# A change to a kernel

A Trainium2 kernel in raw Bass. Each change is traced through the code before it is run; then its result is given, and at the end why.

## The inputs

From the reference program:

~~~python
D_MODEL = 1024
BATCH = 1
SEQ = 256
DEPTH = 2
DEC_BATCH = 8
DEC_SEQ = 8
PAST_LEN = 256
PAGE_SIZE = 128
MIX_WIDTH = D_MODEL
N_MIXERS = 4
GROUP_WIDTH = MIX_WIDTH // N_MIXERS
HEAD_DIM = 64
ATT_HEADS = GROUP_WIDTH // HEAD_DIM
MOBA_BLOCK = 256
MOBA_TOP_K = 3
QUERY_BLOCK = 128
POOL_WINDOWS = (2, 4, 8, 16)
POOL_GROUP = GROUP_WIDTH // len(POOL_WINDOWS)
POOL_HIST = max(POOL_WINDOWS) - 1
CONV_WIDTH = 31
CONV_HIST = CONV_WIDTH - 1
GMLP_CHUNK = 128
GMLP_HEADS = 4
GMLP_HEAD_DIM = GROUP_WIDTH // GMLP_HEADS
IN_COLS = 3 * GROUP_WIDTH + GROUP_WIDTH + 2 * GROUP_WIDTH + 2 * GROUP_WIDTH
FFN_DIM = ((8 * D_MODEL // 3 + 127) // 128) * 128
RMS_EPS = 1e-6
LN_EPS = 1e-5
kernel_name = 'hymba_moba_pool_conv_gmlp_step'
~~~

The reference program's inputs, by name, type and shape:

~~~text
x_prompt: float32 [1, 256, 1024]
x_sample: float32 [8, 8, 1024]
cache_k: float32 [2, 20, 128, 4, 64]
cache_v: float32 [2, 20, 128, 4, 64]
state_pool: float32 [2, 8, 15, 256]
state_conv: float32 [2, 8, 30, 256]
page_table: int32 [8, 2]
ffn1_norm: float32 [2, 1024]
ffn1_w_gate: float32 [2, 1024, 2816]
ffn1_w_up: float32 [2, 1024, 2816]
ffn1_w_down: float32 [2, 2816, 1024]
mix_norm: float32 [2, 1024]
w_in: float32 [2, 1024, 2048]
q_norm: float32 [2, 64]
k_norm: float32 [2, 64]
pool_w: float32 [2, 4, 64, 64]
pool_scale: float32 [2, 256]
conv_w: float32 [2, 31, 256]
conv_b: float32 [2, 256]
conv_ln_g: float32 [2, 256]
conv_ln_b: float32 [2, 256]
conv_pw: float32 [2, 256, 256]
gate_norm: float32 [2, 256]
spatial_w: float32 [2, 4, 128, 128]
spatial_b: float32 [2, 4, 128]
w_out: float32 [2, 1024, 1024]
ffn2_norm: float32 [2, 1024]
ffn2_w_gate: float32 [2, 1024, 2816]
ffn2_w_up: float32 [2, 1024, 2816]
ffn2_w_down: float32 [2, 2816, 1024]
~~~

## The kernel

This version passes the check below. Parts that the changes do not touch are left out, as marked.

~~~python
from contextlib import ExitStack
import concourse.bass as bass
from concourse import mybir
F32 = mybir.dt.float32
F32R = mybir.dt.float32r
I32 = mybir.dt.int32
ALU = mybir.AluOpType
ACT = mybir.ActivationFunctionType
AX = mybir.AxisListType
P = 128
DEPTH, D_MODEL, FFN = 2, 1024, 2816
SEQ, DEC_B, DEC_T = 256, 8, 8
NS = DEC_B * DEC_T
TOK = SEQ + NS
PAST, PAGE = 256, 128
PAGES = PAST // PAGE
HEADS, HEAD = 4, 64
KEYS = PAST + DEC_T
POOL_HIST, CONV_W, CONV_HIST = 15, 31, 30
RMS_EPS, LN_EPS = 1e-6, 1e-5
SCALE = HEAD ** -0.5
DT = D_MODEL // P
FT = FFN // P
GT = 2
IT_G, IT_D, IT_I, IT_O = FT // 2, DT, 4, 2
BASE_G1 = 0
BASE_D1 = BASE_G1 + IT_G
BASE_I = BASE_D1 + IT_D
BASE_O = BASE_I + IT_I
BASE_G2 = BASE_O + IT_O
BASE_D2 = BASE_G2 + IT_G
ITS = BASE_D2 + IT_D
# ... lines 33 to 39 left out
T_I = T_D1 + DT
T_O = T_I + 16
T_G2 = T_O + DT
T_D2 = T_G2 + 4 * IT_G
TILES = T_D2 + DT
V_QG, V_KG, V_PS, V_CB, V_LG, V_LB, V_GG, V_CW = 0, 1, 2, 4, 6, 8, 10, 12
NV = V_CW + CONV_W * GT
CONSTS = (("ones", P), ("ident", P), ("dist", 3 * P), ("alibi", KEYS), ("newm", 2 * NS), ("bmask", NS),
          ("e8", NS), ("gsel", GT * P), ("tril", P), ("hsum", 4 * 8), ("hrep", 4 * P),
          ("first", GT * (POOL_HIST + 1)), ("window", GT))
NC_ = sum(n for _, n in CONSTS)
SMALLS = 8
STATES = 11
class Signal:
    def __init__(self, sem, per_layer, head=0):
        self.sem, self.per, self.head = sem, per_layer, head
    def at(self, layer, k):
        return layer * self.per + (k + self.head)
def hybrid_decoder(nc, xT, w8, w11, gains, vecs, consts, pool_w, conv_pw, sp_wT, sp_b,
# ... lines 59 to 61 left out
    with ctx:
# ... lines 63 to 94 left out
        vec = sb("vec", [P, DEPTH * NV])
# ... lines 96 to 102 left out
        conv_in = sb("conv_in", [P, GT, CONV_HIST + SEQ + DEC_B * (CONV_HIST + DEC_T)])
        pool_in = sb("pool_in", [P, GT, POOL_HIST + SEQ + DEC_B * (POOL_HIST + DEC_T)])
        conv_y = sb("conv_y", [P, GT, TOK])
# ... lines 106 to 112 left out
        prob = sb("prob", [P, HEADS, 3 * P])
# ... lines 114 to 116 left out
        qk = sb("qk", [P, 4, TOK], at=ffn_region)
# ... lines 118 to 138 left out
        qk_root = tmp[0:8, 2, :]
# ... lines 140 to 144 left out
        at, views = 0, {}
# ... lines 146 to 149 left out
        bank = [ctx.enter_context(nc.psum_tensor(f"bank{i}", [P, 512], F32)) for i in range(8)]
        def sig(name, per_layer, head=0):
            return Signal(ctx.enter_context(nc.semaphore(name)), per_layer, head)
# ... lines 153 to 180 left out
        glu_ok = sig("glu_ok", 4)
        taps = sig("taps", 2 * CONV_W)
        batch_taps = sig("batch_taps", 2 * (CONV_HIST - DEC_T + 1))
        late_taps = sig("late_taps", 2 * DEC_T)
        qk_sq = sig("qk_sq", 4)
        qk_sum = sig("qk_sum", 1)
        qk_rt = sig("qk_rt", 1)
        qk_inv = sig("qk_inv", 1)
        qk_rep = sig("qk_rep", 4)
        qk_ok = sig("qk_ok", 4)
        pads = sig("pads", 6)
        sp_ok = sig("sp_ok", 4)
        sp_rep = sig("sp_rep", 1)
        v_tr = sig("v_tr", 2)
        v_copied = sig("v_copied", 2)
        p_scores = sig("p_scores", 4)
        p_biased = sig("p_biased", 4)
        p_max = sig("p_max", 3)
        p_exp = sig("p_exp", 8)
        p_norm = sig("p_norm", 3)
        p_tr = sig("p_tr", 4)
        p_copied = sig("p_copied", 4)
        p_att = sig("p_att", 2)
        p_att_hi = sig("p_att_hi", 2)
        s_scores = sig("s_scores", 2)
        s_biased = sig("s_biased", 2)
        s_max = sig("s_max", 2)
        s_exp = sig("s_exp", 2)
        s_norm = sig("s_norm", 3)
        s_tr = sig("s_tr", 2)
        s_copied = sig("s_copied", 4)
        s_out = sig("s_out", 2)
# ... lines 213 to 224 left out
        gm_ok = sig("gm_ok", 2)
        gm_hi = sig("gm_hi", 2)
        pool_step = sig("pool_step", 12)
        pool_mm = sig("pool_mm", 2)
        pool_hi = sig("pool_hi", 2)
        cv_mean = sig("cv_mean", 1)
        cv_cent = sig("cv_cent", 2)
        cv_sq = sig("cv_sq", 2)
        cv_var = sig("cv_var", 1)
        cv_rt = sig("cv_rt", 1)
        cv_ln = sig("cv_ln", 3)
        cv_act = sig("cv_act", 2)
        cv_pw = sig("cv_pw", 2)
        cv_hi = sig("cv_hi", 2)
        mix_ok = sig("mix_ok", 9)
        P_TR_BANK = (4, 5, 6, 0)
        MIX_ORDER = ((6, 3), (7, 4), (2, 5), (3, 6), (4, 7), (5, 8), (0, 9), (1, 9))
        def split_tokens(ap2d, width, hist):
            prompt = ap2d[:, 0:hist + SEQ]
            rows = ap2d[:, hist + SEQ:hist + SEQ + DEC_B * width].rearrange("p (b t) -> p b t", b=DEC_B)
            return prompt, rows
        def batch(ap2d):
            return ap2d.rearrange("p (b t) -> p b t", b=DEC_B)
        def hold(engine, sem, value):
            engine.wait_ge(sem, value)
            engine.sem_inc(passed.sem, 1)
        block = ctx.enter_context(nc.Block())
        @block.sync
        def _(sp):
            sp.dma_start(gain[:, :], gains).then_inc(gain_in.sem, 16)
            for n in range(2):
                half = slice(n * DT // 2, (n + 1) * DT // 2)
                sp.dma_start(x[:, half, :], xT[:, half, :]).then_inc(x_in[n].sem, 16)
            def load_slot(L, base, i, j, weights, row, halves):
                sp.wait_ge(split.sem, L * split.per + (base + i) * 4 + j + 1)
                first, count = halves[j]
                src = weights[bass.ds(row, 1), j % 2, :, first * P:(first + count) * P].rearrange("a p n -> (a p) n")
                sp.dma_start(raw[:, j, 0:count * P], src).then_inc(raw_in[j].sem, 16)
            def load(L, base, i, weights, row, halves):
                for j in range(4):
                    load_slot(L, base, i, j, weights, row, halves)
# ... lines 266 to 278 left out
            def load_past(L, b):
                one = bass.ds(L, 1)
                for n in range(PAGES):
                    page = sp.value_load(page_row[0:1, bass.ds(b * PAGES + n, 1)],
                                         min_val=0, max_val=cache_v.shape[1] - 1)
                    at_page = bass.ds(page, 1)
                    sp.dma_start(k_all[:, :, bass.ds(b, 1), n * PAGE:(n + 1) * PAGE].rearrange("p c b t -> p c (b t)"),
                                 cache_kT[one, at_page, :, :, :].rearrange("l a p c t -> (l a p) c t")).then_inc(kv_in.sem, 16)
                    sp.dma_start(v_past[:, bass.ds(b * PAGES + n, 1), :].rearrange("p b t -> p (b t)"),
                                 cache_v[one, at_page, :, :].rearrange("l a p n -> (l a p) n")).then_inc(kv_in.sem, 16)
            def store_states(L):
                layer = bass.ds(L, 1)
                sp.wait_ge(mix_ok.sem, mix_ok.at(L, mix_ok.per))
                sp.dma_start(kT[layer, :, :, :].rearrange("l c p t -> p (l c) t"), qk[:, 1:4:2, :]).then_inc(states_out.sem, 16)
                sp.dma_start(vT[layer, :, :, :].rearrange("l c p t -> p (l c) t"), z_v[:, :, :]).then_inc(states_out.sem, 16)
                sp.dma_start(poolT[layer, :, :, :].rearrange("l c p t -> p (l c) t"), pool_in[:, :, SEQ:SEQ + POOL_HIST]).then_inc(states_out.sem, 16)
                sp.dma_start(convT[layer, :, :, :].rearrange("l c p t -> p (l c) t"), conv_in[:, :, SEQ:SEQ + CONV_HIST]).then_inc(states_out.sem, 16)
                sp.dma_start(gateT[layer, :, :, :].rearrange("l c p t -> p (l c) t"), z_w[:, :, SEQ:TOK]).then_inc(states_out.sem, 16)
                for c in range(GT):
# ... lines 298 to 333 left out
        def _(pool):
            pool.sem_inc(split.sem, 4)
            def split_iteration(L, base, i, halves):
                for j in range(4):
                    count = halves[j][1]
                    pool.wait_ge(split_hi.sem, L * split_hi.per + (base + i) * 4 + j + 1)
                    pool.tensor_tensor(w_lo[:, j, 0:count * P], raw[:, j, 0:count * P],
                                       w_hi[:, j, 0:count * P].bitcast(F32), ALU.subtract).then_inc(split.sem, 1)
            def late_history_taps(L):
                pool.wait_ge(qk_ok.sem, qk_ok.at(L, 4))
                pool.wait_ge(glu_ok.sem, glu_ok.at(L, 4))
                hold(pool, batch_taps.sem, batch_taps.at(L, batch_taps.per))
# ... lines 346 to 348 left out
                for n in range(DEC_T):
# ... lines 350 to 355 left out
                    pool.wait_ge(late_taps.sem, late_taps.at(L, 2 * n + 1))
                    pool.tensor_tensor(sums, sums, products, ALU.add).then_inc(late_taps.sem, 1)
            def window_sums(L):
                width = POOL_HIST + SEQ + DEC_B * (POOL_HIST + DEC_T)
                pool.wait_ge(taken.sem, taken.at(L, T_I + 11))
                pool.wait_ge(small_in.sem, small_in.at(L, 16 * SMALLS))
                steps = [0]
                def done(ins):
                    ins.then_inc(pool_step.sem, 1)
                    steps[0] += 1
                    hold(pool, pool_step.sem, pool_step.at(L, steps[0]))
                def add(dst, src, lanes, c, shift, lead):
                    done(pool.tensor_tensor(dst[lanes, c, lead:width], src[lanes, c, lead:width],
                                            src[lanes, c, lead - shift:width - shift], ALU.add))
# ... lines 370 to 416 left out
        def _(pe):
            pe.sem_inc(slots.sem, 4)
            def use_slot(L, base, i, j, out, k_tiles, in_hi, in_lo, first, last, before_k=None):
                pe.wait_ge(split.sem, L * split.per + (base + i) * 4 + (j + 1 + split.head))
                for n, k in enumerate(k_tiles):
                    if before_k:
                        before_k(n, k)
                    hi, lo = w_hi[:, j, n * P:(n + 1) * P], w_lo[:, j, n * P:(n + 1) * P]
                    pe.matmul(out, hi, in_hi[:, k, :], start=first and n == 0, stop=False)
                    pe.matmul(out, hi, in_lo[:, k, :], start=False, stop=False)
                    end = n == len(k_tiles) - 1
                    mm = pe.matmul(out, lo, in_hi[:, k, :], start=False, stop=last and end)
                mm.then_inc(slots.sem, 1)
            def bank_free(L, tile):
                pe.wait_ge(taken.sem, L * taken.per + tile + 1)
            def sum_squares(L, n):
                pe.wait_ge(consts_in.sem, 48)
                pe.wait_ge(summed.sem, L * summed.per + (n + 1) * (DT + 1))
                pe.matmul(bank[6][:, 0:TOK], views["ones"], sumsq[:, :], start=True, stop=True).then_inc(norm_sum.sem, 1)
            def column(L, base, tile0, norm, i, j, first=False):
                bank_free(L, i * 4 + (tile0 + j))
                ready = (lambda n, k: pe.wait_ge(xg_lo_ok.sem, L * xg_lo_ok.per + norm * DT + k + 1)) if first and j == 0 else None
                use_slot(L, base, i, j, bank[j][:, 0:TOK], range(8), xg_hi, xg_lo, True, True, ready)
                if first and j == 0:
                    sum_squares(L, norm)
            def columns(L, base, tile0, norm, i, first=False):
                for j in range(4):
                    column(L, base, tile0, norm, i, j, first)
            def down(L, base, tile0, ffn):
                with pe.Fori(0, IT_D // 2) as i2:
                    for e in range(2):
                        i = i2 * 2 + e
                        pe.wait_ge(taken.sem, L * taken.per + i + (tile0 - 2 + 1 + 4))
                        for j, ks in enumerate((range(0, 6), range(11, 17), range(6, 11), range(17, 22))):
                            pe.wait_ge(h_lo_ok.sem, h_lo_ok.at(L, ffn * FT + ks[-1] + 1))
                            use_slot(L, base, i, j, bank[4 + e][:, 0:TOK], ks, h_hi, h_lo, j == 0, j == 3)
            def gate_up(L, base, tile0, norm):
                columns(L, base, tile0, norm, 0, first=True)
                with pe.Fori(1, IT_G) as i:
                    columns(L, base, tile0, norm, i)
            def qk_sums(L):
                pe.wait_ge(qk_sq.sem, qk_sq.at(L, 4))
                hsum = views["hsum"].rearrange("p (t n) -> p t n", t=4)
                for t in range(4):
                    mm = pe.matmul(bank[4][0:8, 0:TOK], hsum[:, t, :], qk_square[:, t, :], start=t == 0, stop=t == 3)
                mm.then_inc(qk_sum.sem, 1)
            def qk_spread(L):
                pe.wait_ge(qk_inv.sem, qk_inv.at(L, 1))
                hrep = views["hrep"].rearrange("p (t n) -> p t n", t=4)
                for t in range(4):
                    pe.matmul(bank[4 + t][:, 0:TOK], hrep[0:8, t, :], qk_root, start=True, stop=True).then_inc(qk_rep.sem, 1)
            def prompt_scores(L):
                pe.wait_ge(qk_ok.sem, qk_ok.at(L, 4))
                for h in range(HEADS):
                    c, lanes = h // 2, slice(64 * (h % 2), 64 * (h % 2) + 64)
                    for t in range(2):
                        mm = pe.matmul(bank[4 + h][:, t * P:t * P + (t + 1) * P], qk[lanes, 2 * c, t * P:(t + 1) * P],
                                       qk[lanes, 2 * c + 1, 0:(t + 1) * P], start=True, stop=True)
                    mm.then_inc(p_scores.sem, 1)
            def value_rows(L):
                pe.wait_ge(taken.sem, taken.at(L, T_O))
                for c in range(GT):
                    for t in range(2):
                        mm = pe.transpose(bank[3][:, t * 2 * P + c * P:t * 2 * P + (c + 1) * P], z_v[:, c, t * P:(t + 1) * P], ident)
                mm.then_inc(v_tr.sem, 1)
                pe.wait_ge(sp_ok.sem, sp_ok.at(L, 3))
                pe.matmul(bank[1][0:NS, 256:288].rearrange("p (g t) -> p g t", g=HEADS), views["e8"][0:8, :],
                          w_sp[0:8, :, 0:DEC_T], start=True, stop=True).then_inc(sp_rep.sem, 1)
                for c in range(GT):
                    mm = pe.transpose(bank[1][0:NS, c * P:(c + 1) * P], z_v[:, c, SEQ:TOK], ident)
                mm.then_inc(v_tr.sem, 1)
            def batch_scores(L):
                pe.wait_ge(pads.sem, pads.at(L, 6))
                pe.wait_ge(kv_in.sem, kv_in.at(L, kv_in.per))
                for g in range(2):
                    pe.wait_ge(p_biased.sem, p_biased.at(L, g + 1))
                    for b4 in range(4):
                        b = 4 * g + b4
                        for c in range(GT):
                            mm = pe.matmul(bank[4 + g][32 * b4:32 * b4 + 32, 0:KEYS], q_pad[:, c, b, :], k_all[:, c, b, :],
                                           start=c == 0, stop=c == 1)
                    mm.then_inc(s_scores.sem, 1)
            def gate_square_sum(L):
                pe.wait_ge(gm_sq_ok.sem, gm_sq_ok.at(L, 2))
                pe.wait_ge(p_biased.sem, p_biased.at(L, 3))
                for c in range(GT):
                    mm = pe.matmul(bank[6][:, 0:TOK], views["ones"], gm_sq[:, c, :], start=c == 0, stop=c == 1)
                mm.then_inc(gm_sum.sem, 1)
            def conv_mean(L):
                pe.wait_ge(taps.sem, taps.at(L, taps.per))
                pe.wait_ge(late_taps.sem, late_taps.at(L, late_taps.per))
                pe.wait_ge(p_biased.sem, p_biased.at(L, 4))
                for c in range(GT):
                    mm = pe.matmul(bank[7][:, 0:TOK], views["ones"], conv_y[:, c, :], start=c == 0, stop=c == 1)
                mm.then_inc(cv_mean.sem, 1)
            def conv_variance(L):
                pe.wait_ge(cv_sq.sem, cv_sq.at(L, 2))
                for c in range(GT):
                    mm = pe.matmul(bank[7][:, 0:TOK], views["ones"], conv_sq[:, c, :], start=c == 0, stop=c == 1)
                mm.then_inc(cv_var.sem, 1)
            def prompt_attention_transposes(L):
                pe.wait_ge(p_norm.sem, p_norm.at(L, 3))
                pe.wait_ge(s_biased.sem, s_biased.at(L, 2))
                pe.wait_ge(gm_rt.sem, gm_rt.at(L, 1))
                for h in range(HEADS):
                    for n in range(3):
                        mm = pe.transpose(bank[P_TR_BANK[h]][:, n * P:(n + 1) * P], prob[:, h, n * P:(n + 1) * P], ident)
                    mm.then_inc(p_tr.sem, 1)
            def gate_value_rows(L):
                pe.wait_ge(p_copied.sem, p_copied.at(L, 3))
                pe.wait_ge(gm_v.sem, gm_v.at(L, 3))
                for c in range(GT):
                    for t in range(2):
                        mm = pe.transpose(bank[2][:, t * 2 * P + c * P:t * 2 * P + (c + 1) * P], z_w[:, c, t * P:(t + 1) * P], ident)
                mm.then_inc(gm_tr.sem, 1)
                for c in range(GT):
                    mm = pe.transpose(bank[6][0:NS, c * P:(c + 1) * P], z_w[:, c, SEQ:TOK], ident)
                mm.then_inc(gm_tr.sem, 1)
            def prompt_attention(L):
                pe.wait_ge(p_copied.sem, p_copied.at(L, 4))
                pe.wait_ge(v_copied.sem, v_copied.at(L, 1))
                for c in range(GT):
                    for h2 in range(2):
                        h, lanes = 2 * c + h2, slice(64 * h2, 64 * h2 + 64)
                        for t in range(2):
                            for kt in range(t + 1):
                                mm = pe.matmul(bank[4 + c][lanes, t * P:(t + 1) * P], v_tok[:, kt, h * 64:(h + 1) * 64],
                                               prob_t[:, h, (t + kt) * P:(t + kt + 1) * P], start=kt == 0, stop=kt == t)
                    mm.then_inc(p_att.sem, 1)
# ... lines 546 to 561 left out
            def batch_probabilities(L):
                pe.wait_ge(s_norm.sem, s_norm.at(L, 3))
                pe.wait_ge(gm_copied.sem, gm_copied.at(L, 2))
                pe.wait_ge(cv_rt.sem, cv_rt.at(L, 1))
                for g in range(2):
                    for n in range(PAGES):
                        pe.transpose(bank[6 + g][:, n * P:(n + 1) * P], prob_s[:, g, n * P:(n + 1) * P], ident)
                    pe.transpose(bank[6 + g][0:NS, PAST:PAST + P], prob_new[:, g, :, :].rearrange("p b t -> p (b t)"),
                                 ident).then_inc(s_tr.sem, 1)
            def batch_attention(L):
                for g in range(2):
                    pe.wait_ge(s_copied.sem, s_copied.at(L, 2 * g + 2))
                    pe.matmul(bank[2 + g][:, 0:GT * P], prob_nt[:, g, :], v_tok_s[:, :], start=True, stop=False, skip_group_check=True)
                    for b4 in range(4):
                        for n in range(PAGES):
                            mm = pe.matmul(bank[2 + g][32 * b4:32 * b4 + 32, 0:GT * P],
                                           prob_st[:, g, n * P + 32 * b4:n * P + 32 * b4 + 32],
                                           v_past[:, (4 * g + b4) * PAGES + n, :], start=False,
                                           stop=b4 == 3 and n == PAGES - 1, skip_group_check=True)
                    mm.then_inc(s_out.sem, 1)
            def batch_attention_transposes(L):
                pe.wait_ge(s_out_ok.sem, s_out_ok.at(L, 2))
                for c in range(GT):
                    for g in range(2):
                        mm = pe.transpose(bank[6][:, (2 * c + g) * P:(2 * c + g + 1) * P], out_s[:, g, c * P:(c + 1) * P], ident)
                mm.then_inc(s_out_tr.sem, 1)
            def pool_map(L):
                pe.wait_ge(s_out_ok.sem, s_out_ok.at(L, 2))
                pe.wait_ge(pool_step.sem, pool_step.at(L, pool_step.per))
                for c in range(GT):
                    pe.matmul(bank[(7, 3)[c]][:, 0:TOK], w_pool[:, c, :], pool_m[:, c, :], start=True, stop=True).then_inc(pool_mm.sem, 1)
            def conv_map(L):
                pe.wait_ge(mix_ok.sem, mix_ok.at(L, 2))
                pe.wait_ge(cv_act.sem, cv_act.at(L, 2))
                for m in range(GT):
                    for c in range(GT):
                        mm = pe.matmul(bank[4 + m][:, 0:TOK], w_pw[:, c, m * P:(m + 1) * P], conv_y[:, c, :], start=c == 0, stop=c == 1)
                    mm.then_inc(cv_pw.sem, 1)
            with pe.Fori(0, DEPTH) as L:
# ... lines 601 to 630 left out
                with pe.Fori(0, IT_O) as i:
                    for j in range(4):
                        bank_free(L, i * 4 + (T_O + j))
                        counts = dict(MIX_ORDER)
                        ready = (lambda n, k: pe.wait_ge(mix_ok.sem, mix_ok.at(L, counts[k]))) if j == 0 else None
                        use_slot(L, BASE_O, i, j, bank[j][:, 0:TOK], [k for k, _ in MIX_ORDER], mix_hi, mix_lo, True, True, ready)
                gate_up(L, BASE_G2, T_G2, 2)
                down(L, BASE_D2, T_D2, 1)
        @block.scalar
        def _(act):
            act.sem_inc(states_out.sem, 16)
            def root_of_norm(L, n):
                act.wait_ge(norm_sum.sem, norm_sum.at(L, n + 1))
                act.activation(root[:, :], bank[6][:, 0:TOK], ACT.Sqrt, bias=eps_rms, scale=1.0 / D_MODEL).then_inc(norm_root.sem, 1)
            def round_input(gain_col, d):
                act.activation(xg_hi[:, bass.ds(d, 1), :].rearrange("p a t -> p (a t)"), x[:, bass.ds(d, 1), :].rearrange("p a t -> p (a t)"),
                               ACT.Identity, scale=gain[:, bass.ds(gain_col, 1)]).then_inc(xg_hi_ok.sem, 1)
            def norm_input(gain_col, d, e, sum_count):
                round_input(gain_col, d)
                hold(act, summed.sem, sum_count)
                act.activation(square[:, e, :], x[:, bass.ds(d, 1), :].rearrange("p a t -> p (a t)"), ACT.Square).then_inc(squared.sem, 1)
            def round_slot(L, base, i, j, halves):
                count = halves[j][1]
                act.wait_ge(raw_in[j].sem, L * raw_in[j].per + (base + i) * 16 + 16)
                act.wait_ge(slots.sem, L * slots.per + (base + i) * 4 + j + 1)
                act.activation(w_hi[:, j, 0:count * P], raw[:, j, 0:count * P], ACT.Copy).then_inc(split_hi.sem, 1)
            def silu(L, i, m, tile0):
                act.wait_ge(taken.sem, L * taken.per + i * 4 + (tile0 + 2 * m + 1 + taken.head))
                act.activation(tmp[:, 2 + m, :], tmp[:, m, :], ACT.Silu).then_inc(silu_ok.sem, 1)
            def round_h(L, i, m, ffn):
                hold(act, h_ok.sem, L * h_ok.per + i * 2 + (ffn * FT + m + 1))
                act.activation(h_hi[:, bass.ds(i * 2 + m, 1), :].rearrange("p a t -> p (a t)"), tmp[:, 6 + m, :],
                               ACT.Copy).then_inc(h_hi_ok.sem, 1)
            def gate_up(L, base, tile0, ffn):
                def step(i, base_next, i_next, halves):
                    for m in range(2):
                        round_slot(L, base_next, i_next, 2 * m, halves)
                        silu(L, i, m, tile0)
                        round_slot(L, base_next, i_next, 2 * m + 1, halves)
                        round_h(L, i, m, ffn)
                act.preload_act_table(ACT.Silu)
                with act.Fori(0, IT_G - 1) as i:
                    step(i, base, i + 1, HALVES8)
                step(IT_G - 1, base + IT_G, 0, HALVES11)
            def norm_tile(L, tile0, norm, d, e):
                hold(act, taken.sem, L * taken.per + d + (tile0 + 1 + taken.head))
                norm_input(L * (3 * DT) + d + norm * DT, d, e, L * summed.per + d + norm * (DT + 1))
            def down(L, base, tile0, norm, last):
                def step(i, e):
                    for j in range(4):
                        round_slot(L, base, i + 1, j, HALVES11)
                    norm_tile(L, tile0, norm, i, e)
# ... lines 683 to 706 left out
            with act.Fori(0, DEPTH) as L:
# ... lines 708 to 711 left out
                def sigmoid(c):
                    act.wait_ge(taken.sem, taken.at(L, T_I + 2 * c + 2))
                    act.activation(z_g[:, c, :], z_g[:, c, :], ACT.Sigmoid).then_inc(glu_sig.sem, 1)
# ... lines 715 to 726 left out
                act.wait_ge(qk_sum.sem, qk_sum.at(L, 1))
                act.activation(qk_root, bank[4][0:8, 0:TOK], ACT.Sqrt, bias=eps_rms[0:8, :], scale=1.0 / HEAD).then_inc(qk_rt.sem, 1)
                round_slot(L, BASE_I, 3, 2, HALVES8)
                round_slot(L, BASE_I, 3, 3, HALVES8)
                def gelu(z, tile):
                    act.wait_ge(taken.sem, taken.at(L, tile + 1))
                    act.activation(z, z, ACT.Gelu_apprx_tanh).then_inc(gelu_ok.sem, 1)
# ... lines 734 to 741 left out
                for t in range(2):
                    for h in range(HEADS):
                        cols = slice(t * P, t * P + (t + 1) * P)
                        act.activation(prob[:, h, cols], prob[:, h, cols], ACT.Exp, bias=stat[:, 8 + 4 * t + h:9 + 4 * t + h],
                                       scale=SCALE, accum_out=stat[:, 16 + 4 * t + h:17 + 4 * t + h]).then_inc(p_exp.sem, 1)
                round_slot(L, BASE_O, 0, 1, HALVES8)
                act.wait_ge(s_max.sem, s_max.at(L, 2))
# ... lines 749 to 754 left out
                for c in range(GT):
                    act.wait_ge(cv_cent.sem, cv_cent.at(L, c + 1))
                    act.activation(conv_sq[:, c, :], conv_y[:, c, :], ACT.Square).then_inc(cv_sq.sem, 1)
                for h in range(HEADS):
                    act.wait_ge(p_tr.sem, p_tr.at(L, h + 1))
# ... lines 760 to 779 left out
                for c in range(GT):
                    hold(act, cv_ln.sem, cv_ln.at(L, c + 2))
                    act.activation(conv_y[:, c, :], conv_y[:, c, :], ACT.Silu, scale=vec[:, bass.ds(L * NV + (V_LG + c), 1)],
                                   bias=vec[:, bass.ds(L * NV + (V_LB + c), 1)]).then_inc(cv_act.sem, 1)
                for c in range(GT):
                    act.wait_ge(gm_ok.sem, gm_ok.at(L, c + 1))
# ... lines 786 to 789 left out
                for c in range(GT):
                    hold(act, pool_mm.sem, pool_mm.at(L, c + 1))
                    act.activation(mix_hi[:, 2 + c, :], bank[(7, 3)[c]][:, 0:TOK], ACT.Identity,
                                   scale=vec[:, bass.ds(L * NV + (V_PS + c), 1)]).then_inc(pool_hi.sem, 1)
                for c in range(GT):
                    act.wait_ge(cv_pw.sem, cv_pw.at(L, c + 1))
# ... lines 796 to 808 left out
        def _(dve):
# ... lines 810 to 818 left out
            def input_rest(gain_col, d, tile_count):
                one = x[:, bass.ds(d, 1), :].rearrange("p a t -> p (a t)")
                dve.wait_ge(xg_hi_ok.sem, tile_count + 1)
                dve.scalar_tensor_tensor(out=xg_lo[:, bass.ds(d, 1), :].rearrange("p a t -> p (a t)"), in0=one,
                                         scalar=gain[:, bass.ds(gain_col, 1)],
                                         in1=xg_hi[:, bass.ds(d, 1), :].bitcast(F32).rearrange("p a t -> p (a t)"),
                                         op0=ALU.mult, op1=ALU.subtract).then_inc(xg_lo_ok.sem, 1)
            def add_square(squares, signal, tile_count, sum_count):
                dve.wait_ge(signal.sem, tile_count + 1)
                dve.wait_ge(summed.sem, sum_count + 1)
                dve.tensor_tensor(sumsq[:, :], sumsq[:, :], squares, ALU.add).then_inc(summed.sem, 1)
            def invert_norm(L, n):
                dve.wait_ge(norm_root.sem, norm_root.at(L, n + 1))
                dve.reciprocal(rms[:, :], root[:, :]).then_inc(norm_ok.sem, 1)
                dve.memset(sumsq[:, :], 0.0).then_inc(summed.sem, 1)
                hold(dve, norm_ok.sem, norm_ok.at(L, n + 1))
            def gate_up_step(L, base, tile0, ffn, i):
                for m in range(2):
                    f = L * (2 * FT) + i * 2 + (ffn * FT + m + 1)
                    tiles = L * TILES + i * 4 + (tile0 + 2 * m + taken.head)
                    done = L * slots.per + i * 4 + (4 * base + 2 * m + slots.head)
                    dve.wait_ge(slots.sem, done + 1)
                    dve.tensor_tensor(tmp[:, m, :], bank[2 * m][:, 0:TOK], rms[:, :], ALU.mult).then_inc(taken.sem, 1)
                    dve.wait_ge(slots.sem, done + 2)
                    dve.tensor_tensor(tmp[:, 4 + m, :], bank[2 * m + 1][:, 0:TOK], rms[:, :], ALU.mult).then_inc(taken.sem, 1)
                    dve.wait_ge(silu_ok.sem, f)
# ... lines 845 to 850 left out
            def gate_up(L, base, tile0, ffn):
                with dve.Fori(0, IT_G) as i:
                    gate_up_step(L, base, tile0, ffn, i)
            def residual(L, base, tile0, norm, factor, tiles_an_iteration, banks):
                n_banks = len(banks)
                with dve.Fori(0, DT // n_banks) as i:
                    for e in range(n_banks):
                        d = i * n_banks + e
                        slots_a_tile = 4 // tiles_an_iteration
                        dve.wait_ge(slots.sem, L * slots.per + d * slots_a_tile + (4 * base + slots_a_tile + slots.head))
                        one = x[:, bass.ds(d, 1), :].rearrange("p a t -> p (a t)")
                        dve.scalar_tensor_tensor(out=one, in0=bank[banks[e]][:, 0:TOK], scalar=factor, in1=one,
                                                 op0=ALU.mult, op1=ALU.add).then_inc(taken.sem, 1)
                        input_rest(L * (3 * DT) + d + norm * DT, d, L * (3 * DT) + d + norm * DT)
                        add_square(square[:, e % 2, :], squared, L * (3 * DT) + d + (norm - 1) * DT, L * summed.per + d + norm * (DT + 1))
            for d in range(DT):
                input_rest(d, d, d)
            for d in range(DT // 2):
                dve.tensor_tensor(tmp[:, d, :], x[:, d, :], x[:, d, :], ALU.mult).then_inc(squared_first.sem, 1)
            for d in range(DT):
                signal, first = (squared_first, 0) if d < DT // 2 else (squared_too, DT // 2)
                add_square(tmp[:, d, :], signal, d - first, d)
            def take(L, t, dst, b=None):
                dve.wait_ge(slots.sem, slots.at(L, 4 * BASE_I + t + 1))
                dve.tensor_tensor(dst, bank[t % 4][:, 0:TOK], rms[:, :], ALU.mult).then_inc(taken.sem, 1)
            def history(c):
                return split_tokens(conv_in[:, c, :], CONV_HIST + DEC_T, CONV_HIST)[1]
            def prompt_tap(L, k, c):
                dve.wait_ge(taps.sem, L * taps.per + k * GT + (c - 1))
                dve.scalar_tensor_tensor(out=conv_y[:, c, 0:SEQ], in0=conv_in[:, c, bass.ds(k, SEQ)],
                                         scalar=vec[:, bass.ds(L * NV + k * GT + (V_CW + c), 1)],
                                         in1=conv_y[:, c, 0:SEQ], op0=ALU.mult, op1=ALU.add).then_inc(taps.sem, 1)
            def prompt_taps(L, k0, k1):
                if k0 == 0:
                    for c in range(GT):
                        dve.wait_ge(glu_ok.sem, glu_ok.at(L, 2 * c + 1))
                        dve.tensor_scalar(conv_y[:, c, 0:SEQ], conv_in[:, c, 0:SEQ], vec[:, bass.ds(L * NV + (V_CW + c), 1)],
                                          vec[:, bass.ds(L * NV + (V_CB + c), 1)], ALU.mult, ALU.add).then_inc(taps.sem, 1)
                    k0 = 1
                assert (k1 - k0) % 5 == 0
                with dve.Fori(0, (k1 - k0) // 5) as i:
                    for u in range(5):
                        for c in range(GT):
                            prompt_tap(L, i * 5 + (k0 + u), c)
            def history_tap(L, k, c):
                y = batch(conv_y[:, c, SEQ:TOK])
                weight = vec[:, bass.ds(L * NV + k * GT + (V_CW + c), 1)]
                window = history(c)[:, :, bass.ds(k, DEC_T)]
                if isinstance(k, int) and k == 0:
                    dve.tensor_scalar(y, window, weight, vec[:, bass.ds(L * NV + (V_CB + c), 1)], ALU.mult, ALU.add).then_inc(batch_taps.sem, 1)
                else:
                    dve.wait_ge(batch_taps.sem, L * batch_taps.per + k * GT + (c - 1))
                    dve.scalar_tensor_tensor(out=y, in0=window, scalar=weight, in1=y, op0=ALU.mult, op1=ALU.add).then_inc(batch_taps.sem, 1)
            def gate_up_and_history(L, base, tile0, ffn):
                gate_up_step(L, base, tile0, ffn, 0)
# ... lines 906 to 916 left out
            with dve.Fori(0, DEPTH) as L:
# ... lines 918 to 921 left out
                dve.tensor_copy(bias_sp[:, 0:SEQ].rearrange("p (n t) -> p n t", n=2),
                                b_sp[:, :].rearrange("p (n t) -> p n t", n=1).to_broadcast([HEADS, 2, P])).then_inc(sp_ok.sem, 1)
                dve.tensor_copy(batch(bias_sp[:, SEQ:TOK]),
                                b_sp[:, 0:DEC_T].rearrange("p (n t) -> p n t", n=1).to_broadcast([HEADS, DEC_B, DEC_T])).then_inc(sp_ok.sem, 1)
                residual(L, BASE_D1, T_D1, 1, 0.5, 1, (4, 5))
                invert_norm(L, 1)
# ... lines 928 to 930 left out
                for c in range(GT):
                    dve.wait_ge(glu_sig.sem, glu_sig.at(L, c + 1))
                    dve.tensor_tensor(conv_in[:, c, CONV_HIST:CONV_HIST + SEQ], z_a[:, c, 0:SEQ], z_g[:, c, 0:SEQ], ALU.mult).then_inc(glu_ok.sem, 1)
                    dve.tensor_tensor(history(c)[:, :, CONV_HIST:], batch(z_a[:, c, SEQ:TOK]), batch(z_g[:, c, SEQ:TOK]), ALU.mult).then_inc(glu_ok.sem, 1)
                def take_pool(c):
                    dve.wait_ge(slots.sem, slots.at(L, 4 * BASE_I + 8 + 2 * c + 1))
                    dve.tensor_tensor(pool_in[:, c, POOL_HIST:POOL_HIST + SEQ], bank[2 * c][:, 0:SEQ], rms[:, 0:SEQ], ALU.mult)
                    _, rows = split_tokens(pool_in[:, c, :], POOL_HIST + DEC_T, POOL_HIST)
                    dve.tensor_tensor(rows[:, :, POOL_HIST:], batch(bank[2 * c][:, SEQ:TOK]), batch(rms[:, SEQ:TOK]), ALU.mult).then_inc(taken.sem, 1)
                prompt_taps(L, 0, 11)
                take(L, 4, qk[:, 0, :])
                take(L, 5, qk[:, 1, :])
                take(L, 6, qk[:, 2, :])
                prompt_taps(L, 11, 16)
                take(L, 7, qk[:, 3, :])
                prompt_taps(L, 16, 21)
                take_pool(0)
                take(L, 9, z_w[:, 0, :])
                dve.wait_ge(qk_rt.sem, qk_rt.at(L, 1))
                dve.reciprocal(qk_root, qk_root).then_inc(qk_inv.sem, 1)
                take_pool(1)
                take(L, 11, z_w[:, 1, :])
                for t in range(4):
                    dve.wait_ge(qk_rep.sem, qk_rep.at(L, t + 1))
                    dve.scalar_tensor_tensor(out=qk[:, t, :], in0=qk[:, t, :], scalar=vec[:, bass.ds(L * NV + (V_QG, V_KG)[t % 2], 1)],
                                             in1=bank[4 + t][:, 0:TOK], op0=ALU.mult, op1=ALU.mult).then_inc(qk_ok.sem, 1)
                dve.wait_ge(qk_ok.sem, qk_ok.at(L, 4))
                for c in range(GT):
                    for h2 in range(2):
                        lanes, h = slice(64 * h2, 64 * h2 + 64), 2 * c + h2
                        dve.tensor_copy(q_pad[lanes, c, :, h * DEC_T:(h + 1) * DEC_T], batch(qk[lanes, 2 * c, SEQ:TOK])).then_inc(pads.sem, 1)
                    dve.tensor_copy(k_all[:, c, :, PAST:KEYS], batch(qk[:, 2 * c + 1, SEQ:TOK])).then_inc(pads.sem, 1)
                prompt_taps(L, 21, 26)
                take(L, 12, z_u[:, 0, :])
                for h in range(HEADS):
                    dve.wait_ge(p_scores.sem, p_scores.at(L, h + 1))
                    dve.scalar_tensor_tensor(out=prob[:, h, :], in0=views["dist"], scalar=2.0 ** (-8.0 * (h + 1) / HEADS) / SCALE,
                                             in1=bank[4 + h][:, 0:3 * P], op0=ALU.mult, op1=ALU.add).then_inc(p_biased.sem, 1)
                dve.wait_ge(p_biased.sem, p_biased.at(L, 4))
                dve.tensor_reduce(stat[:, 0:4], prob[:, :, 0:P], AX.X, ALU.max).then_inc(p_max.sem, 1)
                dve.tensor_reduce(stat[:, 4:8], prob[:, :, P:3 * P], AX.X, ALU.max).then_inc(p_max.sem, 1)
                dve.wait_ge(p_max.sem, p_max.at(L, 2))
                dve.tensor_scalar(stat[:, 8:16], stat[:, 0:8], -SCALE, None, ALU.mult).then_inc(p_max.sem, 1)
                take(L, 13, z_v[:, 0, :])
                for k in range(26, CONV_W):
                    for c in range(GT):
                        prompt_tap(L, k, c)
                for g in range(2):
                    dve.wait_ge(s_scores.sem, s_scores.at(L, g + 1))
                    dve.tensor_tensor(prob_s[:, g, :], bank[4 + g][:, 0:KEYS], views["alibi"], ALU.add).then_inc(s_biased.sem, 1)
                dve.wait_ge(s_biased.sem, s_biased.at(L, 2))
                dve.tensor_reduce(stat[:, 32:34], prob_s[:, :, :], AX.X, ALU.max).then_inc(s_max.sem, 1)
                dve.wait_ge(s_max.sem, s_max.at(L, 1))
                dve.tensor_scalar(stat[:, 34:36], stat[:, 32:34], -SCALE, None, ALU.mult).then_inc(s_max.sem, 1)
                dve.wait_ge(p_exp.sem, p_exp.at(L, 8))
                dve.reciprocal(stat[:, 24:32], stat[:, 16:24]).then_inc(p_norm.sem, 1)
                dve.wait_ge(p_norm.sem, p_norm.at(L, 1))
                for t in range(2):
                    cols, n = slice(t * P, t * P + (t + 1) * P), (t + 1) * P
                    inv = stat[:, 24 + 4 * t:28 + 4 * t].rearrange("p (h n) -> p h n", n=1).to_broadcast([P, HEADS, n])
                    dve.tensor_tensor(prob[:, :, cols], prob[:, :, cols], inv, ALU.mult).then_inc(p_norm.sem, 1)
                take(L, 14, z_u[:, 1, :])
                dve.wait_ge(cv_mean.sem, cv_mean.at(L, 1))
                for c in range(GT):
                    dve.scalar_tensor_tensor(out=conv_y[:, c, :], in0=bank[7][:, 0:TOK], scalar=-1.0 / (GT * P), in1=conv_y[:, c, :],
                                             op0=ALU.mult, op1=ALU.add).then_inc(cv_cent.sem, 1)
                dve.wait_ge(gm_rt.sem, gm_rt.at(L, 1))
                dve.reciprocal(gm_root[:, :], gm_root[:, :]).then_inc(gm_v.sem, 1)
# ... lines 999 to 1009 left out
                dve.tensor_tensor(prob_new[:, :, :, :],
                                  prob_s[:, :, PAST:KEYS].rearrange("p g (b t) -> p g b t", b=1).to_broadcast([P, 2, DEC_B, DEC_T]),
                                  views["newm"].rearrange("p (g b t) -> p g b t", g=2, b=DEC_B), ALU.mult).then_inc(s_norm.sem, 1)
                dve.wait_ge(cv_rt.sem, cv_rt.at(L, 1))
                dve.reciprocal(conv_root[:, :], conv_root[:, :]).then_inc(cv_ln.sem, 1)
                dve.wait_ge(cv_ln.sem, cv_ln.at(L, 1))
                for c in range(GT):
                    dve.tensor_tensor(conv_y[:, c, :], conv_y[:, c, :], conv_root[:, :], ALU.mult).then_inc(cv_ln.sem, 1)
                dve.wait_ge(sp_rep.sem, sp_rep.at(L, 1))
                dve.wait_ge(v_copied.sem, v_copied.at(L, 2))
# ... lines 1020 to 1023 left out
                def low_part(c, out_lo, src, out_hi):
                    dve.tensor_tensor(out_lo, src, out_hi.bitcast(F32), ALU.subtract).then_inc(mix_ok.sem, 1)
# ... lines 1026 to 1044 left out
                for c in range(GT):
                    for h2 in range(2):
                        lanes, h = slice(64 * h2, 64 * h2 + 64), 2 * c + h2
                        src = bank[6][lanes, 2 * c * P:2 * (c + 1) * P].rearrange("p (b n) -> p b n", b=DEC_B)[:, :, h * DEC_T:(h + 1) * DEC_T]
                        dve.tensor_copy(batch(att_s[lanes, c, :]), src).then_inc(s_att.sem, 1)
                dve.wait_ge(s_att_hi.sem, s_att_hi.at(L, 1))
                low_part(0, mix_lo[:, 0:2, SEQ:TOK], att_s[:, :, :], mix_hi[:, 0:2, SEQ:TOK])
# ... lines 1052 to 1056 left out
def _constants(np):
    BIG = -1.0e30
# ... lines 1059 to 1070 left out
    row = np.arange(P)
# ... lines 1072 to 1088 left out
        lanes = slice(64 * (g % 2), 64 * (g % 2) + 64)
# ... lines 1090 to 1093 left out
def kernel(**inputs):
# ... lines 1095 to 1098 left out
    n_pool = a["cache_k"].shape[1]
    def cols(w):
        d, r, n = w.shape
        return w.reshape(d, r // P, P, n // P, P).transpose(0, 3, 2, 1, 4)
    def halves(first, second):
        both = np.stack([first, second], 2)
        d, it, ab, half = both.shape[:4]
        return both.transpose(0, 1, 2, 4, 3, 5, 6).reshape(d, it, ab, P, -1)
    def gate_up(g, u):
        g, u = cols(g), cols(u)
        pair = lambda w: w.reshape(DEPTH, FT // 2, 2, P, DT, P)
        return halves(pair(g), pair(u))
    def down(w):
        w = cols(w)
        return np.stack([w[:, :, :, :11], w[:, :, :, 11:]], 2).reshape(DEPTH, DT, 2, P, 11 * P)
# ... lines 1114 to 1123 left out
    two = lambda v: v.reshape(DEPTH, GT, P).transpose(2, 0, 1)
# ... lines 1125 to 1130 left out
        lanes = slice(64 * (g % 2), 64 * (g % 2) + 64)
# ... lines 1132 to 1156 left out
    for name, v in arrays.items():
        v = np.ascontiguousarray(v)
        feed[f"in_{name}"] = v
        args.append(nc.dram_tensor(f"in_{name}", v.shape, mybir.dt.from_np(v.dtype), kind="ExternalInput").ap())
    for name, shape in outs.items():
        args.append(nc.dram_tensor(f"out_{name}", shape, F32, kind="ExternalOutput").ap())
# ... lines 1163 to 1167 left out
    def rows(t):
        return np.ascontiguousarray(t.transpose(0, 3, 1, 2)).reshape(DEPTH, -1, width)
    def state(t):
        return np.ascontiguousarray(t.transpose(0, 3, 4, 1, 2)).reshape(DEPTH, DEC_B, -1, width)
# ... lines 1172 to 1180 left out
~~~

## The check

Each version is built for the chip and then run in the instruction-level simulator with its race detector on. The run must end, and the outputs must be finite and agree with the reference within bounds. A version can fail by a data race, a semaphore race, a deadlock, NaN or inf, wrong values, a read of memory that it has not written, or a refusal by the build. The simulator fills memory that was never written with NaN and refuses most reads of bytes that still belong to an earlier tile.

## Change 1, to the kernel above

~~~diff
--- before.py
+++ after.py
@@ -193,8 +193,8 @@
         sp_rep = sig("sp_rep", 1)
         v_tr = sig("v_tr", 2)
         v_copied = sig("v_copied", 2)
-        p_scores = sig("p_scores", 4)
-        p_biased = sig("p_biased", 4)
+        p_scores = sig("p_scores", 2 * HEADS)
+        p_biased = sig("p_biased", 2 * HEADS)
         p_max = sig("p_max", 3)
         p_exp = sig("p_exp", 8)
         p_norm = sig("p_norm", 3)
@@ -237,6 +237,9 @@
         cv_pw = sig("cv_pw", 2)
         cv_hi = sig("cv_hi", 2)
         mix_ok = sig("mix_ok", 9)
+        conv_sum = bank[7][:, :].rearrange("p (c t) -> p c t", c=GT)
+        score = lambda t, h: bank[4][:, h * P:(h + 1) * P] if t == 0 else bank[5 + h // 2][:, h % 2 * 2 * P:(h % 2 + 1) * 2 * P]
+        QK_BANK = (4, 5, 6, 4)
         P_TR_BANK = (4, 5, 6, 0)
         MIX_ORDER = ((6, 3), (7, 4), (2, 5), (3, 6), (4, 7), (5, 8), (0, 9), (1, 9))
         def split_tokens(ap2d, width, hist):
@@ -464,15 +467,16 @@
                 pe.wait_ge(qk_inv.sem, qk_inv.at(L, 1))
                 hrep = views["hrep"].rearrange("p (t n) -> p t n", t=4)
                 for t in range(4):
-                    pe.matmul(bank[4 + t][:, 0:TOK], hrep[0:8, t, :], qk_root, start=True, stop=True).then_inc(qk_rep.sem, 1)
+                    if t == 3:
+                        pe.wait_ge(qk_ok.sem, qk_ok.at(L, 1))
+                    pe.matmul(bank[QK_BANK[t]][:, 0:TOK], hrep[0:8, t, :], qk_root, start=True, stop=True).then_inc(qk_rep.sem, 1)
             def prompt_scores(L):
                 pe.wait_ge(qk_ok.sem, qk_ok.at(L, 4))
-                for h in range(HEADS):
-                    c, lanes = h // 2, slice(64 * (h % 2), 64 * (h % 2) + 64)
-                    for t in range(2):
-                        mm = pe.matmul(bank[4 + h][:, t * P:t * P + (t + 1) * P], qk[lanes, 2 * c, t * P:(t + 1) * P],
-                                       qk[lanes, 2 * c + 1, 0:(t + 1) * P], start=True, stop=True)
-                    mm.then_inc(p_scores.sem, 1)
+                for t in range(2):
+                    for h in range(HEADS):
+                        c, lanes = h // 2, slice(64 * (h % 2), 64 * (h % 2) + 64)
+                        pe.matmul(score(t, h), qk[lanes, 2 * c, t * P:(t + 1) * P], qk[lanes, 2 * c + 1, 0:(t + 1) * P],
+                                  start=True, stop=True).then_inc(p_scores.sem, 1)
             def value_rows(L):
                 pe.wait_ge(taken.sem, taken.at(L, T_O))
                 for c in range(GT):
@@ -489,7 +493,7 @@
                 pe.wait_ge(pads.sem, pads.at(L, 6))
                 pe.wait_ge(kv_in.sem, kv_in.at(L, kv_in.per))
                 for g in range(2):
-                    pe.wait_ge(p_biased.sem, p_biased.at(L, g + 1))
+                    pe.wait_ge(p_biased.sem, p_biased.at(L, 4 + 2 * g))
                     for b4 in range(4):
                         b = 4 * g + b4
                         for c in range(GT):
@@ -498,14 +502,13 @@
                     mm.then_inc(s_scores.sem, 1)
             def gate_square_sum(L):
                 pe.wait_ge(gm_sq_ok.sem, gm_sq_ok.at(L, 2))
-                pe.wait_ge(p_biased.sem, p_biased.at(L, 3))
+                pe.wait_ge(p_biased.sem, p_biased.at(L, 8))
                 for c in range(GT):
                     mm = pe.matmul(bank[6][:, 0:TOK], views["ones"], gm_sq[:, c, :], start=c == 0, stop=c == 1)
                 mm.then_inc(gm_sum.sem, 1)
             def conv_mean(L):
                 pe.wait_ge(taps.sem, taps.at(L, taps.per))
                 pe.wait_ge(late_taps.sem, late_taps.at(L, late_taps.per))
-                pe.wait_ge(p_biased.sem, p_biased.at(L, 4))
                 for c in range(GT):
                     mm = pe.matmul(bank[7][:, 0:TOK], views["ones"], conv_y[:, c, :], start=c == 0, stop=c == 1)
                 mm.then_inc(cv_mean.sem, 1)
@@ -877,14 +880,15 @@
                 return split_tokens(conv_in[:, c, :], CONV_HIST + DEC_T, CONV_HIST)[1]
             def prompt_tap(L, k, c):
                 dve.wait_ge(taps.sem, L * taps.per + k * GT + (c - 1))
-                dve.scalar_tensor_tensor(out=conv_y[:, c, 0:SEQ], in0=conv_in[:, c, bass.ds(k, SEQ)],
+                out = conv_y[:, c, 0:SEQ] if isinstance(k, int) and k == CONV_W - 1 else conv_sum[:, c, :]
+                dve.scalar_tensor_tensor(out=out, in0=conv_in[:, c, bass.ds(k, SEQ)],
                                          scalar=vec[:, bass.ds(L * NV + k * GT + (V_CW + c), 1)],
-                                         in1=conv_y[:, c, 0:SEQ], op0=ALU.mult, op1=ALU.add).then_inc(taps.sem, 1)
+                                         in1=conv_sum[:, c, :], op0=ALU.mult, op1=ALU.add).then_inc(taps.sem, 1)
             def prompt_taps(L, k0, k1):
                 if k0 == 0:
                     for c in range(GT):
                         dve.wait_ge(glu_ok.sem, glu_ok.at(L, 2 * c + 1))
-                        dve.tensor_scalar(conv_y[:, c, 0:SEQ], conv_in[:, c, 0:SEQ], vec[:, bass.ds(L * NV + (V_CW + c), 1)],
+                        dve.tensor_scalar(conv_sum[:, c, :], conv_in[:, c, 0:SEQ], vec[:, bass.ds(L * NV + (V_CW + c), 1)],
                                           vec[:, bass.ds(L * NV + (V_CB + c), 1)], ALU.mult, ALU.add).then_inc(taps.sem, 1)
                     k0 = 1
                 assert (k1 - k0) % 5 == 0
@@ -953,7 +957,7 @@
                 for t in range(4):
                     dve.wait_ge(qk_rep.sem, qk_rep.at(L, t + 1))
                     dve.scalar_tensor_tensor(out=qk[:, t, :], in0=qk[:, t, :], scalar=vec[:, bass.ds(L * NV + (V_QG, V_KG)[t % 2], 1)],
-                                             in1=bank[4 + t][:, 0:TOK], op0=ALU.mult, op1=ALU.mult).then_inc(qk_ok.sem, 1)
+                                             in1=bank[QK_BANK[t]][:, 0:TOK], op0=ALU.mult, op1=ALU.mult).then_inc(qk_ok.sem, 1)
                 dve.wait_ge(qk_ok.sem, qk_ok.at(L, 4))
                 for c in range(GT):
                     for h2 in range(2):
@@ -962,11 +966,13 @@
                     dve.tensor_copy(k_all[:, c, :, PAST:KEYS], batch(qk[:, 2 * c + 1, SEQ:TOK])).then_inc(pads.sem, 1)
                 prompt_taps(L, 21, 26)
                 take(L, 12, z_u[:, 0, :])
-                for h in range(HEADS):
-                    dve.wait_ge(p_scores.sem, p_scores.at(L, h + 1))
-                    dve.scalar_tensor_tensor(out=prob[:, h, :], in0=views["dist"], scalar=2.0 ** (-8.0 * (h + 1) / HEADS) / SCALE,
-                                             in1=bank[4 + h][:, 0:3 * P], op0=ALU.mult, op1=ALU.add).then_inc(p_biased.sem, 1)
-                dve.wait_ge(p_biased.sem, p_biased.at(L, 4))
+                for t in range(2):
+                    for h in range(HEADS):
+                        cols = slice(t * P, t * P + (t + 1) * P)
+                        dve.wait_ge(p_scores.sem, p_scores.at(L, 4 * t + h + 1))
+                        dve.scalar_tensor_tensor(out=prob[:, h, cols], in0=views["dist"][:, cols], scalar=2.0 ** (-8.0 * (h + 1) / HEADS) / SCALE,
+                                                 in1=score(t, h), op0=ALU.mult, op1=ALU.add).then_inc(p_biased.sem, 1)
+                dve.wait_ge(p_biased.sem, p_biased.at(L, 8))
                 dve.tensor_reduce(stat[:, 0:4], prob[:, :, 0:P], AX.X, ALU.max).then_inc(p_max.sem, 1)
                 dve.tensor_reduce(stat[:, 4:8], prob[:, :, P:3 * P], AX.X, ALU.max).then_inc(p_max.sem, 1)
                 dve.wait_ge(p_max.sem, p_max.at(L, 2))
~~~

### Trace

1. Hunks, in order.
 - `p_scores` and `p_biased` go from 4 to `2 * HEADS` = 8 a layer.
 - New names: `conv_sum` (bank 7 as 2 x 256 fp32), `score(t, h)` (bank 4 for t=0, banks 5 and 6 for t=1), `QK_BANK = (4, 5, 6, 4)`.
 - `qk_spread`: t=3 moves from bank 7 to bank 4, behind a `qk_ok` wait.
 - `prompt_scores`: t becomes the outer loop, with one increment per matmul.
 - `batch_scores`: the `p_biased` wait becomes 4 + 2g. `gate_square_sum`: 3 becomes 8. `conv_mean`: its `p_biased` wait is removed.
 - `prompt_tap` and `prompt_taps`: the running sum moves from `conv_y` to bank 7; tap 30 writes `conv_y`.
 - Vector side of qk: `bank[QK_BANK[t]]`.
 - Vector side of the scores: eight biased writes to `prob`, then a wait for 8.

2. Signal counts. For these two signals, whose head is 0, `at` gives `layer * per + k`. PE increments `p_scores` 2 x 4 = 8 times a layer and the Vector engine increments `p_biased` 8 times, equal to the new `per`. In layer 1 the first score wait is 8 + 0 + 0 + 1 = 9 and the last is 16. The printed waits are 4 and 6 (`batch_scores`), 8 (`gate_square_sum`) and 8 (before the reductions). All of them can be met.

3. Shapes. `conv_sum` is 512 columns split as 2 x 256, and SEQ = 256. `score(0, h)` is columns 128h to 128h+128 of bank 4, so h=3 ends at 512. `score(1, h)` gives bank 5 columns 0:256 and 256:512 for h = 0, 1, and bank 6 likewise for h = 2, 3. The matmul widths are (t+1)*128 = 128 and 256, and `views["dist"][:, cols]` is 0:128 and 128:384. Everything fits.

4. Does t=3 of `qk_spread` overwrite bank 4 too early, or deadlock? PE issues t = 0, 1, 2 into banks 4, 5, 6 and then waits `qk_ok.at(L, 1)`. The Vector engine's t=0 operation needs only `qk_rep` at 1, reads bank 4 and increments `qk_ok` on completion. The wait is met and the read is over before the write. The t=3 reader waits `qk_rep` at 4 and reads `bank[QK_BANK[3]]`, which is bank 4.

5. Who touches bank 7 while the taps run? Printed users are conv mean and variance, batch probabilities at g=1 and `pool_map` at c=0; qk t=3 and head 3's scores have left. `conv_mean` waits `taps.at(L, 62)`, so the last tap's read of bank 7 is complete before PE writes it. The removed `p_biased` wait guarded head 3's scores, which no longer sit there. Layer 1's first tap follows layer 0's ScalarE read of bank 7 through the mixer output and the FFN: the printed output columns wait on `mix_ok`, which rests on the rounded mixer input.

6. Tap arithmetic. Tap (k, c) is increment 2k + c + 1. It waits for 2k + c - 1, which is the increment of (k-1, c). For k=1, c=0 that is 1, the initialising `tensor_scalar` of c=0. For k=13, c=1 it is 26, tap (12, 1). For k=30, c=1 it is 60, tap (29, 1). Read-after-write holds through the semaphore, not through queue order. The `Fori` calls cover k = 1..25. The Python loop covers 26..30, so `isinstance(k, int) and k == CONV_W - 1` holds only for 30, which fills `conv_y[:, c, 0:SEQ]` before `conv_mean` reads it.

7. Are the operands legal? Each tap has one PSUM tensor input (`conv_sum`), one SBUF tensor input (`conv_in`) and an SBUF pointer scalar; its output is fp32. The Trainium skill's PSUM page allows VectorE one PSUM tensor input and 4-byte writes. The first `tensor_scalar` writes every byte of `conv_sum` before any read. `conv_mean` starts its group with `start` true, so the Vector engine's data is overwritten there and not accumulated.

8. Scores: PE writes against Vector reads, by bank. PE writes bank 4 four times, `score(0, 0)` to `score(0, 3)`, each with `.then_inc(p_scores.sem, 1)`. The Vector engine waits `p_scores.at(L, 4 * t + h + 1)`, which for t=0, h=0 is 1, and then reads `score(0, 0)`, columns 0:128 of bank 4. At count 1 PE may still be writing columns 128:512 of that bank on all 128 partitions. The bytes are disjoint but bank and quadrants are the same. The PSUM page says that TensorE writing and VectorE reading one bank and quadrant collide even at disjoint columns.

9. Does another wait cover it? Before this loop come `prompt_taps(L, 21, 26)` and `take(L, 12, z_u[:, 0, :])`. The take waits for slot 13 of BASE_I. If PE issued all the scores before column 12, matmul completion in program order would cover them. PE's layer body (lines 601 to 630) is left out, so that order cannot be read. The printed Vector order, take 12 and then scores, agrees with column 12 first, in which case the take does not order the scores. The long taps make an overlap in time unlikely but do not order anything.

10. The same question for t=1. `score(1, 0)` and `score(1, 1)` share bank 5. The wait for h=0 is 5, while matmul 6 writes columns 256:512 of bank 5. Bank 6 repeats this with counts 7 and 8. Before the change each head had its own bank and incremented after both its matmuls, so a reader never met a writer in its bank. Later PE reuse is sound: `batch_scores` enters bank 4 after 4 biased reads and bank 5 after 6, and bank 6 waits for 8.

11. PE against itself. `lanes` alternates between partitions 0:64 and 64:128, so successive K=64 matmuls are different row tiles, and h = 0, 1, 2, 3 now all write bank 4. The PSUM page says that different row tiles must not access one bank at the same time and that software must order them. No semaphore stands between these matmuls. The old layout put neighbouring heads in separate banks. This is a second conflict, and it does not depend on the left-out PE order; whether the detector sees it is less certain.

12. Weighing. Bank 7 as accumulator, the counts and the removed wait hold up. The weak place is several score matmuls sharing a bank while the Vector engine is released after the first of them; row tiles sharing that bank come second. A left-out order with the scores ahead of column 12 could close the first. The forecast is a PSUM bank conflict reported as a data race, met first at bank 4 in layer 0.

Verdict before the run: it fails with a data race (chance of passing: 36 in 100).

### Result

The version failed with a data race.

~~~text
PsumBankConflict: PSUM bank conflict (core 0): PE WRITE(bank4) and the earlier PE WRITE(bank4) both use PSUM bank 4, partitions 0-31, and nothing orders them: the earlier instruction is PE instruction #1907 and engine PE is only synchronized with PE instructions through #1882. PSUM collision: two Tensor Engine matmuls from different row tiles (stationary operands at SBUF partitions 0 and 64, tiling mode 64x128) write the same PSUM bank quadrant (partitions 0-127 and 0-127) without ordering. The PE array runs different row tiles of one tiling mode concurrently; on trn2 this is NRT error 1004 (PSUM_COLLISION) at 4 or more fp32 columns per matmul and silently wrong sums at 1-2 columns.
Prior Instruction I-2284 :  PE Matmult wait:S[qk_ok]>=R[PE_tmp_2176] out=[dt.float32@bank4_set:[[512, 128], [1, 128]]] in=[dt.float32@qk_83_set+320:[[1280, 64], [1, 128]], dt.float32@qk_83_set:[[1280, 64], [1, 128]]] start_tensor_calc=True stop_tensor_calc=True tile_size=(64, 128) tile_position=(0, 0)  update:S[p_scores]++1
Current Instruction I-2285 :  PE Matmult out=[dt.float32@bank4_set+128:[[512, 128], [1, 128]]] in=[dt.float32@qk_83_set+82240:[[1280, 64], [1, 128]], dt.float32@qk_83_set+81920:[[1280, 64], [1, 128]]] start_tensor_calc=True stop_tensor_calc=True tile_size=(64, 128) tile_position=(64, 0)  update:S[p_scores]++1
~~~

## Trying a fix

Step 11 found it: I-2284 and I-2285 are `score(0, 0)` and `score(0, 1)`, row tiles 0 and 64 in bank 4, and PE is synchronised only through #1882, before #1907. Steps 8 and 10 name the vector reads that also need whole-bank counts.

~~~diff
--- before.py
+++ after.py
@@ -476,4 +476,6 @@
                     for h in range(HEADS):
                         c, lanes = h // 2, slice(64 * (h % 2), 64 * (h % 2) + 64)
+                        if h:
+                            pe.wait_ge(p_scores.sem, p_scores.at(L, 4 * t + h))
                         pe.matmul(score(t, h), qk[lanes, 2 * c, t * P:(t + 1) * P], qk[lanes, 2 * c + 1, 0:(t + 1) * P],
                                   start=True, stop=True).then_inc(p_scores.sem, 1)
@@ -970,5 +972,5 @@
                     for h in range(HEADS):
                         cols = slice(t * P, t * P + (t + 1) * P)
-                        dve.wait_ge(p_scores.sem, p_scores.at(L, 4 * t + h + 1))
+                        dve.wait_ge(p_scores.sem, p_scores.at(L, 4 if t == 0 else 6 + h // 2 * 2))
                         dve.scalar_tensor_tensor(out=prob[:, h, cols], in0=views["dist"][:, cols], scalar=2.0 ** (-8.0 * (h + 1) / HEADS) / SCALE,
                                                  in1=score(t, h), op0=ALU.mult, op1=ALU.add).then_inc(p_biased.sem, 1)
~~~

Each neighbouring pair of score matmuls within one t is now ordered by its completion count, so row tiles never overlap in banks 4, 5 or 6. The vector reads wait for 4, 6 or 8, after the last write to their bank. PE waits only on its own earlier increments, and the total stays 8 a layer, so no deadlock arises. The remaining risk is a left-out user of bank 7 that meets the tap sums, which the first fault could have hidden. Chance of passing: 85 in 100.

The patched version passed the check.

The run confirms that both edits together pass the check; neither was run alone, and the patched version was not run on a chip. The patch cures the fault and keeps the new bank layout. It gives up the overlap of neighbouring heads' matmuls. One wait is more than needed: at t=1, h=2 is the first score in bank 6, yet it waits for h=1 in bank 5. The vector engine's waits also ask for a higher count than before at five of its eight reads.

## Why change 1 failed

The deciding rule stands in the message and on the Trainium skill's PSUM page: matmuls from different row tiles must not write one bank at the same time, and software must order them. Before the change `bank[4 + h]` gave each head a bank of its own, so each bank took score matmuls from one row tile.

A chip would be harmed: the page measured error 1004 at 4 or more fp32 columns for such writes, and these have 128 or 256.

The trace in hindsight. Step 11 decided it, and it holds. Step 12 ranked it second, behind the vector read of step 8; the message reports the PE pair. Step 11's doubt whether the detector sees row tiles is settled: it does.

The rule of steps 8 and 10 holds too, while step 9 left open whether a left-out order covers those reads. No run reported that conflict. The patched version waits for 4, 6 and 8, each after the last score matmul into the bank read, so it does not rest on that order.

To carry over. When matmuls with K below 128 are repacked so that several share a PSUM bank, list each one's start partition in SBUF. Where two of them of one tiling mode, from different row tiles, write the same quadrants of that bank, require that the later one is ordered after the earlier one's completion, by a wait (directly or through another engine) or an explicit drain.
